# A change to a kernel

A Trainium2 kernel in Tile. Each change is traced through the code before it is run; then its result is given, and at the end why.

## The inputs

From the reference program:

~~~python
D_MODEL = 1024
BATCH = 1
SEQ = 128
DEPTH = 2
DEC_BATCH = 1
DEC_SEQ = 256
PAST_LEN = 128
GRID_W = 64
WIN_H = 8
WIN_W = 16
HEAD_DIM = 64
ATTN_WIDTH = D_MODEL // 2
N_HEADS = ATTN_WIDTH // HEAD_DIM
SGU_WIDTH = D_MODEL // 4
SGU_GROUPS = 4
SGU_GROUP_DIM = SGU_WIDTH // SGU_GROUPS
CHUNK = 128
FNET_WIDTH = D_MODEL // 4
FNET_GROUPS = 4
FNET_GROUP_DIM = FNET_WIDTH // FNET_GROUPS
N_BRANCH = 3
D_FF = 2816
N_MOD = 9
Q_BLOCK = 128
IN_SPLITS = [ATTN_WIDTH, 2 * ATTN_WIDTH, 3 * ATTN_WIDTH, 3 * ATTN_WIDTH + SGU_WIDTH,
             3 * ATTN_WIDTH + 2 * SGU_WIDTH, 3 * ATTN_WIDTH + 2 * SGU_WIDTH + FNET_WIDTH]
IN_COLS = IN_SPLITS[-1] + N_BRANCH * D_MODEL
MOD_SCALE = 0.3
RMS_EPS = 1e-6
NEG_INF = -1e30
kernel_name = 'hybrid_natten_sgu_fnet_macaron_step'
_drawn_inputs = setup_inputs
def setup_inputs(seed: int = 0) -> dict:
    key = jax.random.key(seed)
    ks = jax.random.split(key, 24)
    def nrm(k, shape, s):
        return jax.random.normal(k, shape, jnp.float32) * s
    return {
        'x_prompt': nrm(ks[0], (BATCH, SEQ, D_MODEL), 1.0),
        'x_sample': nrm(ks[1], (DEC_BATCH, DEC_SEQ, D_MODEL), 1.0),
        'cache_k': nrm(ks[2], (DEC_BATCH, DEPTH, PAST_LEN, N_HEADS, HEAD_DIM), 1.0),
        'cache_v': nrm(ks[3], (DEC_BATCH, DEPTH, PAST_LEN, N_HEADS, HEAD_DIM), 1.0),
        'c': nrm(ks[4], (DEC_BATCH, D_MODEL), 1.0),
        'c_ctx': nrm(ks[5], (D_MODEL,), 1.0),
        'w_mod': nrm(ks[6], (DEPTH, D_MODEL, N_MOD * D_MODEL), MOD_SCALE * D_MODEL ** -0.5),
        'b_mod': nrm(ks[7], (DEPTH, N_MOD * D_MODEL), 0.02),
        'g_norm': 1.0 + nrm(ks[8], (DEPTH, 3, D_MODEL), 0.02),
        'ffn_w_gate': nrm(ks[9], (DEPTH, 2, D_MODEL, D_FF), D_MODEL ** -0.5),
        'ffn_w_up': nrm(ks[10], (DEPTH, 2, D_MODEL, D_FF), D_MODEL ** -0.5),
        'ffn_w_down': nrm(ks[11], (DEPTH, 2, D_FF, D_MODEL), D_FF ** -0.5),
        'w_in': nrm(ks[12], (DEPTH, D_MODEL, IN_COLS), D_MODEL ** -0.5),
        'b_gate': nrm(ks[13], (DEPTH, N_BRANCH, D_MODEL), 0.02),
        'rpb': nrm(ks[14], (DEPTH, N_HEADS, 2 * WIN_H - 1, 2 * WIN_W - 1), 0.1),
        'sgu_norm': 1.0 + nrm(ks[15], (DEPTH, SGU_WIDTH), 0.02),
        'sgu_w': nrm(ks[16], (DEPTH, SGU_GROUPS, CHUNK, CHUNK), CHUNK ** -0.5),
        'sgu_b': nrm(ks[17], (DEPTH, SGU_GROUPS, CHUNK), 0.02),
        'p_attn': nrm(ks[18], (DEPTH, ATTN_WIDTH, D_MODEL), ATTN_WIDTH ** -0.5),
        'p_sgu': nrm(ks[19], (DEPTH, SGU_WIDTH, D_MODEL), SGU_WIDTH ** -0.5),
        'p_fnet': nrm(ks[20], (DEPTH, FNET_WIDTH, D_MODEL), FNET_WIDTH ** -0.5),
        'w_out': nrm(ks[21], (DEPTH, D_MODEL, D_MODEL), D_MODEL ** -0.5),
        'g_final': 1.0 + nrm(ks[22], (D_MODEL,), 0.02),
    }
def setup_inputs(seed=0):
    import zlib
    import numpy as np
    out = dict(_drawn_inputs(seed))
    spreads = {}
    factors = {'cache_k': 5.329,
     'cache_v': 4.448,
     'g_norm': 2.833,
     'b_gate': 8.0,
     'rpb': 64.0,
     'sgu_norm': 8.0,
     'sgu_b': 8.0,
     'g_final': 7.76}
    for name, (base, spread) in spreads.items():
        noise = np.random.default_rng([zlib.crc32(name.encode()), seed]).standard_normal(out[name].shape)
        drawn = base * np.exp(spread * noise) if base else spread * noise
        out[name] = __import__('jax').numpy.asarray(drawn.astype(out[name].dtype))
    for name, factor in factors.items():
        out[name] = (out[name] * factor).astype(out[name].dtype)
    return out
~~~

## The kernel

This version passes the check below. Parts that the changes do not touch are left out, as marked.

~~~python
from collections import deque
from contextlib import ExitStack
import numpy as np
import concourse.bass as bass
import concourse.tile as tile
from concourse import mybir
from concourse._compat import with_exitstack
F32 = mybir.dt.float32
F32R = mybir.dt.float32r
I32 = mybir.dt.int32
AF = mybir.ActivationFunctionType
ALU = mybir.AluOpType
AX = mybir.AxisListType
DM = 1024
NL = 2
DFF = 2816
NF = DFF // 128
NT = 384
# ... lines 19 to 35 left out
):
    nc = tc.nc
    PE, ACT, DVE, POOL, SP = nc.tensor, nc.scalar, nc.vector, nc.gpsimd, nc.sync
    const = ctx.enter_context(tc.tile_pool(name="const", bufs=1))
    hp = ctx.enter_context(tc.tile_pool(name="hp", bufs=1))
    zp = ctx.enter_context(tc.tile_pool(name="zp", bufs=1))
    rawp = ctx.enter_context(tc.tile_pool(name="rawp", bufs=2))
    hlp = ctx.enter_context(tc.tile_pool(name="hlp", bufs=NB))
    tmp = ctx.enter_context(tc.tile_pool(name="tmp", bufs=5))
    small = ctx.enter_context(tc.tile_pool(name="small", bufs=2))
    ps_mm = ctx.enter_context(tc.tile_pool(name="ps_mm", bufs=4, space=bass.MemoryType.PSUM))
    ps_a = ctx.enter_context(tc.tile_pool(name="ps_a", bufs=3, space=bass.MemoryType.PSUM))
    ps_m = ctx.enter_context(tc.tile_pool(name="ps_m", bufs=1, space=bass.MemoryType.PSUM))
# ... lines 49 to 52 left out
        return ps_a.tile([128, 512], F32, tag="a", name=name)
    def t384(name="t"):
        return tmp.tile([128, NT], F32, tag="t", name=name)
# ... lines 56 to 63 left out
    prow = [tmp.tile([128, 128], F32, tag="t", name=f"prow{l}") for l in range(NL)]
# ... lines 65 to 67 left out
    modt = [const.tile([128, 9, 8, 2], F32, name=f"modt{l}") for l in range(NL)]
# ... lines 69 to 85 left out
    def cond_setup():
        ps = abank("cT")
        pe_T(ps[:, 0:16], crow)
        th = small.tile([128, 16], F32, tag="cth", name="cth")
        ACT.activation(out=th, in_=ps[:, 0:16], func=AF.Tanh, scale=0.5)
        sl = small.tile([128, 16], F32, tag="csl", name="csl")
        DVE.scalar_tensor_tensor(out=sl, in0=th, scalar=1.0, in1=ps[:, 0:16], op0=ALU.add, op1=ALU.mult)
        for i in range(2):
            DVE.tensor_scalar(out=condT[:, :, i], in0=sl[:, 8 * i:8 * i + 8], scalar1=0.5, scalar2=None,
                              op0=ALU.mult)
    def pcol_setup(l):
        ps = abank("pT")
        pe_T(ps[:, 0:128], prow[l])
        DVE.tensor_copy(pcol[l], ps[:, 0:128])
        DVE.tensor_scalar(out=hbg[l], in0=pcol[l][:, 96:120], scalar1=0.5, scalar2=None, op0=ALU.mult)
    pending = []
    def flush():
# ... lines 103 to 112 stand in the diff
        for kk in range(2):
            for j in range(4):
                PE.matmul(acc[32 * j:32 * j + 32, 0:256], lhsT=condT[:, 2 * cc + kk, :],
                          rhs=raw[:, kk, j * 256:(j + 1) * 256],
                          start=(cc == 0 and kk == 0), stop=(cc == 3 and kk == 1))
        if cc == 3:
            flush()
            accs = small.tile([128, 256], F32, tag="accs", name="accs", bufs=1)
            ACT.copy(accs, acc[:, 0:256])
            def fin():
                ps = abank("msel")
                for t in range(2):
                    PE.matmul(ps[:, t * 8:t * 8 + 8], lhsT=accs[:, t * 128:(t + 1) * 128], rhs=sel,
                              start=True, stop=True)
                pv = ps[:, 0:16].rearrange("p (t j i) -> p t j i", t=2, j=4)
                mo = modt[l][:, seg].rearrange("p (j t) i -> p t j i", t=2)
                bo = pcol[l][:, seg * 8:seg * 8 + 8].rearrange("p (j t) -> p t j", t=2)
                for t in range(2):
                    DVE.tensor_tensor(out=mo[:, t], in0=pv[:, t],
                                      in1=bo[:, t].unsqueeze(2).to_broadcast([128, 4, 2]), op=ALU.add)
            pending.append(fin)
    modq = deque()
    mod_left = deque()
    def mod_half(pool, l, seg, hf):
        raws = {}
        accs = {}
        def load(cc):
            raws[cc] = pool.tile([128, 2, 512], F32, tag="mraw", name="mraw", bufs=2)
            c0 = seg * 1024 + hf * 512
            POOL.dma_start(out=raws[cc], in_=w_mod[l][cc * 256:(cc + 1) * 256, c0:c0 + 512]
                         .rearrange("(k p) m -> p k m", p=128))
        def mac(k, i):
            if k == 0 and i == 0:
                accs["d"] = pool.tile([128, 2, 512], F32, tag="macc", name="macc", bufs=1)
            acc = accs["d"]
            if k == 0:
                DVE.tensor_scalar(out=acc[:, i], in0=raws[0][:, 0], scalar1=condT[:, 0, i:i + 1], scalar2=None,
                                  op0=ALU.mult)
            else:
                DVE.scalar_tensor_tensor(out=acc[:, i], in0=raws[k // 2][:, k % 2], scalar=condT[:, k, i:i + 1],
                                         in1=acc[:, i], op0=ALU.mult, op1=ALU.add)
        def fin1():
            ps = ps_m.tile([128, 512], F32, tag="m", name="modacc")
            for i in range(2):
                for q in range(2):
                    j = 2 * i + q
                    PE.matmul(ps[32 * j:32 * j + 32, 0:256], lhsT=ones,
                              rhs=accs["d"][:, i, q * 256:(q + 1) * 256], start=True, stop=True)
            a = small.tile([128, 256], F32, tag="accs", name="accs", bufs=1)
            ACT.copy(a, ps[:, 0:256])
            accs["s"] = a
        def fin2():
# ... lines 165 to 168 left out
            mo = modt[l][:, seg, 4 * hf:4 * hf + 4, :].rearrange("p (q t) i -> p t i q", t=2)
            b0 = seg * 8 + 4 * hf
            bo = pcol[l][:, b0:b0 + 4].rearrange("p (q t) -> p t q", t=2)
            for t in range(2):
                DVE.tensor_tensor(out=mo[:, t], in0=ps[:, 4 * t:4 * t + 4].rearrange("p (i q) -> p i q", i=2),
                                  in1=bo[:, t].unsqueeze(1).to_broadcast([128, 2, 2]), op=ALU.add)
        ops = [lambda: (load(0), load(1))]
        for k in range(8):
            ops.append(lambda k=k: mac(k, 0))
            ops.append(lambda k=k: (mac(k, 1), load(k // 2 + 2) if k % 2 == 1 and k < 5 else None))
        return ops, fin1, fin2
    mod_done = set()
# ... lines 181 to 199 stand in the diff
                    continue
                else:
                    return
            op = modq.popleft()
            if op is not None:
                op()
    def mod_need(pool, l, seg):
        while not ((l, seg, 0) in mod_done and (l, seg, 1) in mod_done):
            if modq:
                op = modq.popleft()
                if op is not None:
                    op()
            elif mod_fin:
                mod_fin.pop()()
            else:
                mod_start(pool, mod_left.popleft())
    def mod_close():
        while modq:
            modq_op = modq.popleft()
            if modq_op is not None:
                modq_op()
        while mod_fin:
            mod_fin.pop()()
    mod_raws = {}
    def mod_load(pool, l, seg, q):
        raw = pool.tile([128, 8, 256], F32, tag="st", name="rawm")
        c0 = seg * 1024 + q * 256
        SP.dma_start(out=raw, in_=w_mod[l][:, c0:c0 + 256].rearrange("(k p) m -> p k m", p=128))
        mod_raws[l, seg, q] = raw
    def mod_cols(l, seg, q):
        raw = mod_raws.pop((l, seg, q))
        acc = ps_m.tile([128, 512], F32, tag="m", name="modacc")
        for k in (0, 2, 4, 6, 1, 3, 5, 7):
            j = k // 2
            PE.matmul(acc[32 * j:32 * j + 32, 0:256], lhsT=condT[:, k, :], rhs=raw[:, k, :],
                      start=(k % 2 == 0), stop=(k % 2 == 1))
        accs = small.tile([128, 256], F32, tag="accs", name="accs", bufs=1)
        ACT.copy(accs, acc[:, 0:256])
        ps = abank("msel")
        for t in range(2):
            PE.matmul(ps[:, 2 * t:2 * t + 2], lhsT=accs[:, t * 128:(t + 1) * 128], rhs=sel2, start=True, stop=True)
        b0 = seg * 8 + 2 * q
        DVE.tensor_tensor(out=modt[l][:, seg, 2 * q:2 * q + 2, :],
                          in0=ps[:, 0:4].rearrange("p (t i) -> p t i", t=2),
                          in1=pcol[l][:, b0:b0 + 2].unsqueeze(2).to_broadcast([128, 2, 2]), op=ALU.add)
    hT = [hp.tile([128, NT], F32, name=f"h{m}") for m in range(ND)]
    st = {}
    def square_acc(m):
        if m == 0:
            a = tmp.tile([128, NT], F32, tag="ssqa", name="ssqa", bufs=1)
            ACT.activation(out=a, in_=hT[m], func=AF.Square)
            st["acc"] = a
        else:
            s = t384("sq")
            ACT.activation(out=s, in_=hT[m], func=AF.Square)
            DVE.tensor_tensor(out=st["acc"], in0=st["acc"], in1=s, op=ALU.add)
    def rstd_tok():
        ps = abank("ssq")
# ... lines 258 to 261 left out
        DVE.tensor_scalar(out=v, in0=ps[:, 0:3], scalar1=1.0 / DM, scalar2=EPS, op0=ALU.mult, op1=ALU.add)
# ... lines 263 to 265 left out
    def norm_scale(l, n, ks=slice(0, 8)):
        if ks.start == 0:
            st["s"] = small.tile([128, 8, 2], F32, tag="sg", name="sg")
        s = st["s"]
        g = pcol[l][:, 72 + 8 * n + ks.start:72 + 8 * n + ks.stop]
        DVE.scalar_tensor_tensor(out=s[:, ks], in0=modt[l][:, 3 * n + 1, ks], scalar=1.0,
                                 in1=g.unsqueeze(2).to_broadcast([128, ks.stop - ks.start, 2]),
                                 op0=ALU.add, op1=ALU.mult)
    def hs_tile(l, n, m):
        if m == 0:
            st["hs"] = ([], [])
        s, sh = st["s"], modt[l][:, 3 * n, m, :]
        hi = zp.tile([128, NX], F32R, tag=f"zh{m}", name=f"xh{m}")
        for (a, b, i) in RG:
            ACT.activation(out=hi[:, a:b], in_=hT[m][:, a:b], func=AF.Copy, scale=s[:, m, i:i + 1])
        ACT.copy(hi[:, NT:NX], sh)
        lo = zp.tile([128, NX], F32R, tag=f"zl{m}", name=f"xl{m}")
        for (a, b, i) in RG:
            DVE.scalar_tensor_tensor(out=lo[:, a:b], in0=hT[m][:, a:b], scalar=s[:, m, i:i + 1],
                                     in1=hi[:, a:b].bitcast(F32), op0=ALU.mult, op1=ALU.subtract)
        DVE.tensor_tensor(out=lo[:, NT:NX], in0=sh, in1=hi[:, NT:NX].bitcast(F32), op=ALU.subtract)
        st["hs"][0].append(hi)
        st["hs"][1].append(lo)
    def rstd_row(r):
# ... lines 290 to 293 left out
        st["rb"] = tmp.tile([128, NT], F32, tag="rbs", name="rbs", bufs=1)
        ACT.copy(st["rb"], rb[:, 0:NT])
    def norm_z(l, n, ks):
# ... lines 297 to 300 left out
        def mul(k):
            t = ts[k] = t384("zt")
            if k % 4 == 3:
                for (a, b, i) in RG:
                    DVE.scalar_tensor_tensor(out=t[:, a:b], in0=hT[k][:, a:b], scalar=s[:, k, i:i + 1],
                                             in1=rb[:, a:b], op0=ALU.mult, op1=ALU.mult)
            else:
                DVE.tensor_tensor(out=t, in0=hT[k], in1=rb, op=ALU.mult)
        mul(ks[0])
        for n_, k in enumerate(ks):
            t = ts[k]
            sh = modt[l][:, 3 * n, k, :]
# ... lines 313 to 316 left out
            else:
                u = t384("zu")
                for (a, b, i) in RG:
                    ACT.activation(out=u[:, a:b], in_=t[:, a:b], func=AF.Identity,
                                   scale=s[:, k, i:i + 1], bias=sh[:, i:i + 1])
                ACT.copy(hi[:, 0:NT], u)
# ... lines 323 to 325 left out
            if k % 4 == 3:
                for (a, b, i) in RG:
                    DVE.scalar_tensor_tensor(out=lo[:, a:b], in0=t[:, a:b], scalar=sh[:, i:i + 1],
                                             in1=hi[:, a:b].bitcast(F32), op0=ALU.add, op1=ALU.subtract)
            else:
                DVE.tensor_tensor(out=lo[:, 0:NT], in0=u, in1=hi[:, 0:NT].bitcast(F32), op=ALU.subtract)
            st["z"][0].append(hi[:, 0:NT])
            st["z"][1].append(lo[:, 0:NT])
    def resid(m, ps, gate, nxt):
# ... lines 335 to 343 stand in the diff
            for i, ps in zip(ids, pss):
                mm3(ps[:, 0:NX], wk(i, k), xk(st["hs"], k), k == 0, k == ND - 1)
            if k == 2:
                r = rstd_tok()
# ... lines 348 to 354 left out
    def raw_fin(ps, x):
        b = small.tile([128, 2], F32, tag="rawb", name="rawb")
        DVE.tensor_copy(b, ps[:, NT:NX])
        DVE.tensor_tensor(out=x, in0=ps[:, 0:NT], in1=st["rb"], op=ALU.mult)
        for (a, c_, i) in RG:
            DVE.tensor_scalar(out=x[:, a:c_], in0=x[:, a:c_], scalar1=b[:, i:i + 1], scalar2=None, op0=ALU.add)
    def split(dst_pool, u, tag, shape=None, bufs=None):
        shape = shape or [128, NT]
        hi = dst_pool.tile(shape, F32R, tag=tag + "h", name=tag + "h")
        ACT.copy(hi, u)
        lo = dst_pool.tile(shape, F32R, tag=tag + "l", name=tag + "l")
        DVE.tensor_tensor(out=lo, in0=u, in1=hi.bitcast(F32), op=ALU.subtract)
        return hi, lo
    class Chunk:
        def __init__(self, shape, loads):
            self.shape, self.loads, self.raw = shape, loads, None
        def get(self):
            if self.raw is None:
                flat = rawp.tile([128, 2048], F32, tag="raw", name="raw")
                k, n = self.shape
                self.raw = flat[:, 0:k * n].rearrange("p (k n) -> p k n", k=k)
                for (k0, k1, src) in self.loads:
                    SP.dma_start(out=self.raw[:, k0:k1, :], in_=src.rearrange("(k p) m -> p k m", p=128))
            return self.raw
# ... lines 379 to 384 stand in the diff
            it = items[nsplit[0]]
            raw = it["chunk"].get()
            k0, k1, n0, n1 = it["view"]
            v = raw[:, k0:k1, n0:n1]
# ... lines 389 to 393 left out
            ACT.copy(wh, v)
# ... lines 395 to 397 left out
    def add_item(chunk, view):
        items.append({"chunk": chunk, "view": view})
        return len(items) - 1
    def add_unit(fn, ids=()):
        units.append((list(ids), fn))
    def mm3(ps, w, x, first, last):
        (wh, wl), (xh, xl) = w, x
        PE.matmul(ps, lhsT=wh, rhs=xh, start=first, stop=False)
        PE.matmul(ps, lhsT=wh, rhs=xl, start=False, stop=False)
        PE.matmul(ps, lhsT=wl, rhs=xh, start=False, stop=last)
    def mm3t(ps, x, w, first, last):
        (wh, wl), (xh, xl) = w, x
        PE.matmul(ps, lhsT=xh, rhs=wh, start=first, stop=False)
        PE.matmul(ps, lhsT=xh, rhs=wl, start=False, stop=False)
        PE.matmul(ps, lhsT=xl, rhs=wh, start=False, stop=last)
# ... lines 413 to 415 left out
    def xk(x, k):
        return x[0][k], x[1][k]
    def ffn(l, f, n, nxt, first=False):
        S = {}
# ... lines 420 to 443 stand in the diff
                pss = [mmbank() for _ in ids]
                pl = st["startpool"]
                for q in range(4):
                    mod_load(pl, l, 3 * n + 1, q)
# ... lines 448 to 464 left out
        def first_joint(ids):
            def run():
                pss = raw_joint(ids, l, n)
                xs = []
                for ps in pss:
                    x = t384("gx")
                    raw_fin(ps, x)
                    xs.append(x)
# ... lines 473 to 476 left out
        def joint(ids, evs):
            def run():
                pss = [mmbank() for _ in ids]
# ... lines 480 to 486 left out
        def single(i, m, ev):
            def run():
# ... lines 489 to 493 left out
                pop()
            return run
        for mp in range(NF // 2):
# ... lines 497 to 501 left out
            if mp == 0 and first:
                add_unit(start_joint(ig + iu), ig + iu)
            elif mp == 0:
                holds.add(ig[0] + 4)
                add_unit(first_joint(ig), ig)
                S["ju"] = iu
            elif mp == 1 and not first:
# ... lines 509 to 517 left out
        def down(i, m, kb, nk):
            def run():
# ... lines 520 to 524 left out
                for k in range(nk):
                    mm3(ps[:, 0:NT], wk(i, k), (S["hh"][kb + k], S["hl"][kb + k]),
                        kb + k == 0, kb + k == NF - 1)
                flush()
                if kb + nk == NF:
                    resid(m, ps, S["gate"], nxt)
                if m < 6:
                    pop()
            return run
        def gate():
            mod_need(S["pool"], l, 3 * n + 2)
            if nxt is not None:
                mod_need(S["pool"], nxt[0], 3 * nxt[1])
# ... lines 538 to 544 stand in the diff
        for mp in range(4):
            for (kb, nk) in ((0, 8), (8, 8), (16, 6)):
                cd = Chunk((nk, 256), [(0, nk, ffn_w_down[l, f][kb * 128:(kb + nk) * 128,
                                                                mp * 256:mp * 256 + 256])])
                for e in range(2):
# ... lines 550 to 555 left out
    def mixer(l, nxt):
        S = {}
        fills = deque()
        att = deque()
        def P(shape, dt, tag):
            return S["pool"].tile(shape, dt, tag=tag, name=tag)
# ... lines 562 to 579 stand in the diff
            for e in range(2):
                off = rpb.offset + l * 8 * 465 + (5 - e) * 31 - 48
                POOL.dma_start(out=rb[64 * e:64 * e + 64],
                               in_=bass.AP(rpb.tensor, off, [[1, 64], [465, 8], [1, 219]]))
            S["rb"] = rb
            wsr = tmp.tile([128, 4, 128], F32, tag="ws", name="wsr", bufs=1)
            POOL.dma_start(out=wsr, in_=sgu_w[l].rearrange("g p q -> p g q"))
            S["wsr"] = wsr
            d = P([128, 1536], F32, "D")
# ... lines 589 to 594 left out
            S["sgn"] = P([128, 256], F32, "g10")
            bsb = S["bsb"] = P([128, 2, 128], F32, "g11")
# ... lines 597 to 600 left out
            vc = P([128, 512], F32, "vc")
            POOL.dma_start(out=vc, in_=cache_v[0, l].rearrange("t h d -> t (h d)"))
            S["vc"] = vc
        def ws_T():
# ... lines 605 to 607 left out
            S["wsT"] = P([128, 4, 128], F32, "pt")
            DVE.tensor_copy(S["wsT"], ps.rearrange("p (g q) -> p g q", g=4))
            kc = tmp.tile([128, 512], F32, tag="ws", name="kc", bufs=1)
            POOL.dma_start(out=kc, in_=cache_k[0, l].rearrange("t h d -> t (h d)"))
            S["kc"] = kc
        def tm(c0, ev):
            ids = []
            for kh in range(2):
                ck = Chunk((4, 512), [(0, 4, w_in[l][kh * 512:(kh + 1) * 512, c0:c0 + 512])])
                for half in range(2):
                    ids.append(add_item(ck, (2 * half, 2 * half + 2, 0, 512)))
            def mk(j, i):
                def run():
                    if j == 0:
                        S["tm"] = [mmbank() for _ in range(3)]
# ... lines 623 to 636 left out
        def fm(c0, ncols, ev, skip=0):
            for cc in range(skip, ncols // 256):
                ck = Chunk((8, 256), [(0, 8, w_in[l][:, c0 + cc * 256:c0 + cc * 256 + 256])])
                for e in range(2):
                    i = add_item(ck, (0, 8, e * 128, e * 128 + 128))
                    def run(i=i, m=2 * cc + e):
# ... lines 643 to 649 left out
        def gelu2(x, out, n):
            x2 = t384("gx2")[:, 0:n]
            ACT.activation(out=x2, in_=x, func=AF.Square)
            w = t384("gw")[:, 0:n]
            DVE.tensor_scalar(out=w, in0=x2, scalar1=0.044715, scalar2=1.0, op0=ALU.mult, op1=ALU.add)
            DVE.tensor_tensor(out=w, in0=w, in1=x, op=ALU.mult)
            th = t384("gth")[:, 0:n]
            ACT.activation(out=th, in_=w, func=AF.Tanh, scale=GC)
            DVE.scalar_tensor_tensor(out=out, in0=th, scalar=1.0, in1=x, op0=ALU.add, op1=ALU.mult)
        def ev_vf(pss):
            S["fv"] = P([128, 3, 512], F32, "A")
            vs, f = S["fv"][:, :, 0:256], S["fv"][:, :, 256:512]
            ss = small.tile([128, 3], F32, tag="vss", name="vss")
            for t in range(3):
                ACT.copy(f[:, t], pss[t][:, 256:512])
            xs = [pss[t][:, 0:256] for t in range(3)]
            ws = [t384("gx2")[:, 0:256] for t in range(3)]
            for w, x in zip(ws, xs):
                ACT.activation(out=w, in_=x, func=AF.Square)
            for w, x in zip(ws, xs):
                DVE.tensor_scalar(out=w, in0=w, scalar1=0.044715, scalar2=1.0, op0=ALU.mult, op1=ALU.add)
                DVE.tensor_tensor(out=w, in0=w, in1=x, op=ALU.mult)
            for w in ws:
                ACT.activation(out=w, in_=w, func=AF.Tanh, scale=GC)
            for t in range(3):
                DVE.scalar_tensor_tensor(out=vs[:, t], in0=ws[t], scalar=1.0, in1=xs[t], op0=ALU.add, op1=ALU.mult)
            for t in range(3):
                ACT.activation(out=ws[t], in_=vs[:, t], func=AF.Square, accum_out=ss[:, t:t + 1])
            va = small.tile([128, 3], F32, tag="vva", name="vva")
            DVE.tensor_scalar(out=va, in0=ss, scalar1=0.25 / 256, scalar2=EPS, op0=ALU.mult, op1=ALU.add)
            vr = small.tile([128, 3], F32, tag="vrs", name="vrs")
            POOL.tensor_tensor(out=vr, in0=va, in1=mhalf[:, 0:3], op=ALU.pow)
            DVE.tensor_scalar(out=vr, in0=vr, scalar1=0.5, scalar2=None, op0=ALU.mult)
            for t in range(3):
                DVE.scalar_tensor_tensor(out=vs[:, t], in0=vs[:, t], scalar=vr[:, t:t + 1], in1=S["sgn"],
                                         op0=ALU.mult, op1=ALU.mult)
            for m in range(2):
                att.append(lambda m=m: fnet1(m))
            for m in range(2):
                att.append(lambda m=m: fnet2(m))
        def fnet1(m):
# ... lines 691 to 697 left out
            for q in range(2):
                x = P([128, NT], F32, f"ob{m}{'hl'[q]}")
                ACT.copy(x[:, 0:128], pa[:, q * 128:(q + 1) * 128])
                DVE.tensor_copy(x[:, 128:384], pb[:, q * 256:(q + 1) * 256])
                S["fx", m, q] = x
        def fnet2(m):
# ... lines 704 to 706 left out
            S.setdefault("oc", []).append(split(S["pool"], ps[:, 0:NT], f"oc{m}"))
        def ev_us(m, ps):
            if m == 0:
                S["u"] = P([128, 2, NT], F32, "B")
            gelu2(ps[:, 0:NT], S["u"][:, m], NT)
            if m == 1:
                att.append(sgu)
        def sgu():
            vs = S["fv"][:, :, 0:256]
            S["ob"] = []
            for gt in range(2):
                ps = abank("sg")
                for t in range(3):
                    for e in range(2):
# ... lines 721 to 723 left out
                mx = t384("sgm")
                DVE.tensor_tensor(out=mx.rearrange("p (t q) -> p t q", t=3),
                                  in0=ps[:, 0:NT].rearrange("p (t q) -> p t q", t=3),
                                  in1=S["bsb"][:, gt].unsqueeze(1).to_broadcast([128, 3, 128]), op=ALU.add)
                DVE.scalar_tensor_tensor(out=mx, in0=S["u"][:, gt], scalar=0.5, in1=mx,
                                         op0=ALU.mult, op1=ALU.mult)
                S["ob"].append(split(S["pool"], mx, f"ob{gt}"))
        def bias_build():
            tb = P([128, 8, 6, 64], F32, "tb")
            POOL.memset(tb, NEG)
            for hh in range(0, 8, 2):
                ps = abank("rev")
                PE.matmul(ps[:, 0:438], lhsT=rev, rhs=S["rb"][:, hh:hh + 2, :], start=True, stop=True)
                pv = ps[:, 0:438].rearrange("p (h x) -> p h x", h=2)
                for s in range(6):
                    DVE.copy_predicated(tb[:, hh:hh + 2, s, :], win.unsqueeze(1).to_broadcast([128, 2, 64]),
                                        pv[:, :, 31 * s:31 * s + 64])
            S["tb"] = tb
        def kc_T():
# ... lines 743 to 745 left out
            S["kcT"] = P([128, 4, 128], F32, "kcT")
            ACT.copy(S["kcT"], ps.rearrange("p (j q) -> p j q", j=4))
        def ev_q(m, ps):
            ACT.copy(S["q"][m], ps[:, 0:NT])
        def ev_k(m, ps):
            if m == 0:
                S["k"] = [P([128, NT], F32, f"k{j}") for j in range(4)]
            ACT.copy(S["k"][m], ps[:, 0:NT])
            if m == 0:
                att.append(kc_T)
                att.append(bias_build)
            if m == 3:
                att.append(k_out)
        def k_out():
# ... lines 760 to 762 left out
            ko = tmp.tile([128, 512], F32, tag="ws", name="ko", bufs=1)
            DVE.tensor_copy(ko, ps)
            POOL.dma_start(out=new_k[0, l].rearrange("t h d -> t (h d)"), in_=ko)
        def ev_v(pss):
            S["v"] = P([128, 3, 512], F32, "v")
            for t in range(3):
# ... lines 769 to 774 stand in the diff
            q0 = 128 + qt * 128
            ps = abank("S")
            PE.matmul(ps[:, 0:256], lhsT=S["q"][h // 2][rows(h), q0:q0 + 128],
                      rhs=S["k"][h // 2][rows(h), 128:384], start=True, stop=True)
            PE.matmul(ps[:, 256:384], lhsT=S["q"][h // 2][rows(h), q0:q0 + 128],
                      rhs=S["kcT"][rows(h), h // 2], start=True, stop=True)
            sc = t384("sc")
            tb = S["tb"][:, h].rearrange("p s k -> p (s k)")
            DVE.scalar_tensor_tensor(out=sc[:, 0:256], in0=ps[:, 0:256], scalar=0.125,
                                     in1=tb[:, (2 - 2 * qt) * 64:(2 - 2 * qt) * 64 + 256],
                                     op0=ALU.mult, op1=ALU.add)
            ACT.activation(out=sc[:, 256:384], in_=ps[:, 256:384], func=AF.Copy, scale=0.125)
            mx = small.tile([128, 1], F32, tag="mx", name="mx")
            DVE.reduce_max(out=mx, in_=sc, axis=AX.X)
            nm = small.tile([128, 1], F32, tag="nm", name="nm")
# ... lines 790 to 801 stand in the diff
            if qt == 0:
                S["pt", h] = S["pool"].tile([128, 3, 256], F32, tag=("B", "pt")[h % 2], name="pt")
            ACT.copy(S["pt", h][:, :, qt * 128:(qt + 1) * 128], ps[:, 0:384].rearrange("p (j q) -> p j q", j=3))
        def pv_sample(h):
            pt = S.pop(("pt", h))
# ... lines 807 to 810 left out
            for j in range(3):
                lhsT = S["v"][:, 1 + j, hs] if j < 2 else S["vc"][:, hs]
                PE.matmul(ps[rows(h), 0:256], lhsT=lhsT, rhs=pt[:, j], start=(j == 0), stop=(j == 2))
            if h % 2 == 1:
                j = h // 2
                ACT.copy(S["oa"][j][0][:, 128:384], ps[:, 0:256])
                DVE.tensor_tensor(out=S["oa"][j][1][:, 128:384], in0=ps[:, 0:256],
                                  in1=S["oa"][j][0][:, 128:384].bitcast(F32), op=ALU.subtract)
        def s_prompt(hg):
            ps = abank("Sp")
            for e in range(4):
                h = 2 * e + hg
                PE.matmul(ps[:, e * 128:(e + 1) * 128], lhsT=S["q"][h // 2][rows(h), 0:128],
                          rhs=S["k"][h // 2][rows(h), 0:128], start=True, stop=True)
            pv3 = ps.rearrange("p (e k) -> p e k", e=4)
            mx = small.tile([128, 4], F32, tag="mx4", name="mx4")
            DVE.reduce_max(out=mx, in_=pv3, axis=AX.X)
# ... lines 828 to 850 stand in the diff
                PE.matmul(ps[rows(h), e * 128:(e + 1) * 128],
                          lhsT=S["v"][:, 0, h * 64:(h + 1) * 64], rhs=ppt[:, e], start=True, stop=True)
            pv3 = ps[rows(hg)].rearrange("p (e q) -> p e q", e=4)
            oh, ol = S["oahl"]
            ACT.copy(oh[rows(hg), :, 0:128], pv3)
            DVE.tensor_tensor(out=ol[rows(hg), :, 0:128], in0=pv3, in1=oh[rows(hg), :, 0:128].bitcast(F32),
                              op=ALU.subtract)
        def plan_attention():
            oah, oal = P([128, 4, NT], F32R, "R"), P([128, 4, NT], F32R, "A")
            S["oahl"] = (oah, oal)
# ... lines 861 to 882 stand in the diff
                S["q"] = [P([128, NT], F32, f"q{j}") for j in range(4)]
                pss = raw_joint(ids, l, 1)
                loads()
                norm_z(l, 1, [4, 5, 6, 7])
                for m, ps in enumerate(pss):
                    raw_fin(ps, S["q"][m])
                att.append(ws_T)
# ... lines 890 to 892 left out
        holds.add(iq[0] + 4)
# ... lines 894 to 899 left out
        def ev_gate(br):
            def ev(m, ps):
                th = S["pool"].tile([128, NT], F32, tag=((f"q{m}" if m < 4 else f"k{m - 4}") if br == 0 else f"g{br}{m % 2}"), name="gth")
                ACT.activation(out=th, in_=ps[:, 0:NT], func=AF.Tanh, scale=0.5,
                               bias=hbg[l][:, br * 8 + m:br * 8 + m + 1])
                S["g", br, m] = th
# ... lines 906 to 919 left out
        def proj_bc(mp):
# ... lines 921 to 923 left out
            def run():
                wh, wl = items[i]["w"]
                for e in range(2):
# ... lines 927 to 929 left out
                    for br, src, k0 in ((1, S["ob"], 0), (2, S["oc"], 2)):
# ... lines 931 to 933 left out
                        ys.append(ps)
                    if m == 0:
                        S["acc"] = P([128, 4, NT], F32, "D")
                    elif m == 4:
                        S["acc45"] = P([128, 2, NT], F32, "acc45")
                    elif m == 6:
                        S["acc67"] = P([128, 2, NT], F32, "acc67")
                    acc = S["acc"][:, m] if m < 4 else S["acc45"][:, m - 4] if m < 6 else S["acc67"][:, m - 6]
                    DVE.scalar_tensor_tensor(out=acc, in0=S.pop(("g", 1, m)), scalar=1.0, in1=ys[0][:, 0:NT],
                                             op0=ALU.add, op1=ALU.mult)
                    t = t384("yc")
                    DVE.scalar_tensor_tensor(out=t, in0=S.pop(("g", 2, m)), scalar=1.0, in1=ys[1][:, 0:NT],
                                             op0=ALU.add, op1=ALU.mult)
                    DVE.tensor_tensor(out=acc, in0=acc, in1=t, op=ALU.add)
# ... lines 948 to 957 left out
        def drain():
            while att:
                att.popleft()()
            while fills:
                fills.popleft()()
# ... lines 963 to 965 left out
            DVE.tensor_scalar(out=g, in0=modt[l][:, 5], scalar1=0.5, scalar2=None, op0=ALU.mult)
            S["gate"] = g
            norm_scale(*nxt)
        add_unit(drain)
        def proj_a(mp):
# ... lines 971 to 973 left out
            def run():
                wh, wl = items[i]["w"]
                for e in range(2):
# ... lines 977 to 981 left out
                    t = t384("ya")
                    DVE.scalar_tensor_tensor(out=t, in0=S.pop(("g", 0, m)), scalar=1.0, in1=ps[:, 0:NT],
                                             op0=ALU.add, op1=ALU.mult)
                    DVE.tensor_tensor(out=t, in0=t, in1=S.pop(("acc", m)), op=ALU.add)
                    hi = P([128, NT], F32R, ("ob0h", "ob0l", "ob1h", "ob1l", "oc0h", "oc0l", "oc1h", "oc1l")[m])
                    ACT.copy(hi, t)
                    if m == 0:
                        S["ml"] = P([128, ND, NT], F32R, "tb")
                    lo = S["ml"][:, m]
                    DVE.tensor_tensor(out=lo, in0=t, in1=hi.bitcast(F32), op=ALU.subtract)
                    S["mixh"].append(hi)
                    S["mixl"].append(lo)
# ... lines 994 to 997 left out
        for mp in range(4):
            ck = Chunk((8, 256), [(0, 8, w_out[l][:, mp * 256:mp * 256 + 256])])
            ids = [add_item(ck, (0, 8, e * 128, e * 128 + 128)) for e in range(2)]
            def run(ids=ids, m0=2 * mp):
                pss = [mmbank() for _ in ids]
# ... lines 1003 to 1005 left out
                for e, ps in enumerate(pss):
                    resid(m0 + e, ps, S["gate"], nxt)
# ... lines 1008 to 1015 left out
    def load_x():
        es = st["startes"] = ExitStack()
        pl = st["startpool"] = es.enter_context(tc.tile_pool(name="st", bufs=9))
        xp = pl.tile([128, 1024], F32, tag="xp", name="xp", bufs=1)
# ... lines 1020 to 1025 left out
        for t in range(3):
            sq = pl.tile([128, 1024], F32, tag="xsq", name="xsq", bufs=1)
            ACT.activation(out=sq, in_=xt[t], func=AF.Square, accum_out=ss[:, t:t + 1])
        v = small.tile([128, 3], F32, tag="var", name="var")
        DVE.tensor_scalar(out=v, in0=ss, scalar1=1.0 / DM, scalar2=EPS, op0=ALU.mult, op1=ALU.add)
        r = st["r0"] = small.tile([128, 3], F32, tag="rstd", name="rstd")
        POOL.tensor_tensor(out=r, in0=v, in1=mhalf[:, 0:3], op=ALU.pow)
        for m in range(ND):
            ps = mmbank("xT")
            for t in range(3):
# ... lines 1036 to 1042 stand in the diff
        pcol_setup(1)
        POOL.dma_start(out=win, in_=k_win)
        POOL.dma_start(out=rev, in_=k_rev)
    add_unit(prologue)
    mod_left.extend((l, sg, hf) for l in range(NL) for sg in range(9) for hf in range(2) if l or sg > 1)
    ffn(0, 0, 0, (0, 1), first=True)
# ... lines 1049 to 1053 left out
    def final():
        r = rstd_tok()
        banks = [[mmbank("y0"), mmbank("y1")], [mmbank("y2"), mmbank("y3")], [abank("y4"), abank("y5")]]
        for m in range(ND):
            y = t384("y")
            DVE.tensor_scalar(out=y, in0=hT[m], scalar1=pcol[0][:, 120 + m:121 + m], scalar2=None, op0=ALU.mult)
            for t in range(3):
                pe_T(banks[t][m // 4][:, (m % 4) * 128:(m % 4) * 128 + 128], y[:, t * 128:(t + 1) * 128])
        for t in range(3):
            for q in range(2):
                o = rawp.tile([128, 512], F32, tag="raw", name="yo")
                if q == 0:
                    DVE.tensor_scalar(out=o, in0=banks[t][q], scalar1=r[:, t:t + 1], scalar2=None, op0=ALU.mult)
                else:
                    ACT.activation(out=o, in_=banks[t][q], func=AF.Copy, scale=r[:, t:t + 1])
                dst = y_prompt[0] if t == 0 else y_sample[0, (t - 1) * 128:t * 128]
                SP.dma_start(out=dst[:, q * 512:(q + 1) * 512], in_=o)
    add_unit(final)
    for ids, fn in units:
        if ids:
            ensure(ids[-1] + 1)
# ... lines 1075 to 1080 stand in the diff
_OUTS = [((1, 128, 1024), 'float32'), ((1, 256, 1024), 'float32'),
         ((1, 2, 128, 8, 64), 'float32'), ((1, 2, 128, 8, 64), 'float32')]
def _constants():
    ident = np.eye(128, dtype=np.float32)
    sel = np.zeros((128, 8), np.float32)
# ... lines 1086 to 1107 left out
def kernel(**inputs):
# ... lines 1109 to 1116 left out
    for name, a in srcs:
        arrays[f"in_{name}_dram"] = a
        args.append(nc.dram_tensor(f"in_{name}_dram", a.shape, _mybir.dt.from_np(a.dtype), kind="ExternalInput").ap())
    for i, (shape, dtype) in enumerate(_OUTS):
        dt = _mybir.dt.from_np(_np.dtype(dtype))
        args.append(nc.dram_tensor(f"out_{i}_dram", shape, dt, kind="ExternalOutput").ap())
# ... lines 1123 to 1126 left out
~~~

## The check

Each version is built for the chip and then run in the instruction-level simulator with its race detector on. The run must end, and the outputs must be finite and agree with the reference within bounds. A version can fail by a data race, a semaphore race, a deadlock, NaN or inf, wrong values, a read of memory that it has not written, or a refusal by the build. The simulator fills memory that was never written with NaN and refuses most reads of bytes that still belong to an earlier tile. Tile gives a tile its slot at its first write; tiles of one tag take their slots in the order in which the code first writes them, while other ready work may be reordered; a deadlock over slots is found when the kernel is built.

## Change 1, to the kernel above

~~~diff
--- before.py
+++ after.py
@@ -103,10 +103,13 @@
         while pending:
             pending.pop(0)()
     modacc = {}
-    def mod_chunk(l, seg, cc):
-        raw = rawp.tile([128, 2, 1024], F32, tag="raw", name="rawm")
+    mod_rawc = {}
+    def mod_chunk_load(l, seg, cc):
+        raw = mod_rawc[l, seg, cc] = rawp.tile([128, 2, 1024], F32, tag="raw", name="rawm")
         SP.dma_start(out=raw, in_=w_mod[l][cc * 256:(cc + 1) * 256, seg * 1024:(seg + 1) * 1024]
                      .rearrange("(k p) m -> p k m", p=128))
+    def mod_chunk(l, seg, cc):
+        raw = mod_rawc.pop((l, seg, cc))
         if cc == 0:
             modacc[0] = ps_m.tile([128, 512], F32, tag="m", name="modacc")
         acc = modacc[0]
@@ -181,19 +184,18 @@
     mod_fin = []
     def mod_start(pool, half):
         ops, fin1, fin2 = mod_half(pool, *half)
-        modq.extend(ops[:4])
+        modq.extend(ops[:8])
         modq.append(lambda: [f() for f in (mod_fin and [mod_fin.pop()] or [])])
-        modq.extend(ops[4:])
-        modq.extend([None] * 3)
-        modq.append(fin1)
-        def later():
+        modq.extend(ops[8:])
+        modq.extend([None] * 8)
+        def last():
             fin2()
             mod_done.add(half)
-        modq.append(lambda: mod_fin.append(later))
+        modq.append(lambda: (fin1(), mod_fin.append(last)))
     def mod_pop(pool, n, left):
         for j in range(n):
             if not modq:
-                if mod_left and left - j >= 24:
+                if mod_left and left - j >= 27:
                     mod_start(pool, mod_left.popleft())
                 elif mod_fin:
                     mod_fin.pop()()
@@ -335,9 +337,9 @@
         for (a, b, i) in RG:
             DVE.scalar_tensor_tensor(out=hT[m][:, a:b], in0=ps[:, a:b], scalar=gate[:, m, i:i + 1],
                                      in1=hT[m][:, a:b], op0=ALU.mult, op1=ALU.add)
-        square_acc(m)
+        later.append(lambda: square_acc(m))
         if nxt is not None:
-            hs_tile(*nxt, m)
+            later.append(lambda: hs_tile(*nxt, m))
     def raw_joint(ids, l, n):
         pss = [abank("raw") for _ in ids]
         for k in range(ND):
@@ -379,6 +381,7 @@
     items = []
     units = []
     holds = set()
+    later = []
     nsplit = [0]
     def ensure(n):
         while nsplit[0] < min(n, len(items)) and nsplit[0] not in holds:
@@ -420,24 +423,24 @@
         def open_pool():
             S["es"] = ExitStack()
             S["pool"] = S["es"].enter_context(tc.tile_pool(name="ffn", bufs=1))
-        S["left"] = 3 * (44 - (4 if first else 6) + 18)
+        S["left"] = 4 * (44 - (4 if first else 6) + 18)
         mod_done.update((0, sg, hf) for sg in range(2) for hf in range(2))
         def pop():
-            mod_pop(S["pool"], 3, S["left"])
-            S["left"] -= 3
+            later.append(lambda left=S["left"]: mod_pop(S["pool"], 4, left))
+            S["left"] -= 4
         S["hh"], S["hl"] = [None] * NF, [None] * NF
         if not first:
             add_unit(open_pool)
         def ev_g(m, ps):
-            th = t384("th")
-            ACT.activation(out=th, in_=ps[:, 0:NT], func=AF.Tanh, scale=0.5)
             a = S["pool"].tile([128, NT], F32, tag=f"ga{m % 2}", name="ga")
-            DVE.scalar_tensor_tensor(out=a, in0=th, scalar=1.0, in1=ps[:, 0:NT], op0=ALU.add, op1=ALU.mult)
+            ACT.activation(out=a, in_=ps[:, 0:NT], func=AF.Silu)
             S["a", m] = a
         def ev_u(m, ps):
             u = t384("hu")
             DVE.tensor_tensor(out=u, in0=S.pop(("a", m)), in1=ps[:, 0:NT], op=ALU.mult)
-            S["hh"][m], S["hl"][m] = split(S["pool"], u, f"f{m}")
+            def fin():
+                S["hh"][m], S["hl"][m] = split(S["pool"], u, f"f{m}")
+            later.append(fin)
         def start_joint(ids):
             def run():
                 rstd_row(st["r0"])
@@ -538,7 +541,7 @@
                 mod_need(S["pool"], nxt[0], 3 * nxt[1] + 1)
             flush()
             g = small.tile([128, 8, 2], F32, tag="gq", name="gq")
-            DVE.tensor_scalar(out=g, in0=modt[l][:, 3 * n + 2], scalar1=0.25, scalar2=None, op0=ALU.mult)
+            DVE.tensor_scalar(out=g, in0=modt[l][:, 3 * n + 2], scalar1=0.5, scalar2=None, op0=ALU.mult)
             S["gate"] = g
             if nxt is not None:
                 norm_scale(*nxt)
@@ -562,18 +565,20 @@
         def afill(n=1):
             for _ in range(n):
                 if att:
-                    att.popleft()()
-                elif fills:
-                    fills.popleft()()
+                    later.append(att.popleft())
+                if fills:
+                    later.append(fills.popleft())
         def start():
             S["es"] = ExitStack()
             S["pool"] = S["es"].enter_context(tc.tile_pool(name="mix", bufs=1))
+            segs = []
             for sg in (5, 6, 7):
                 due = [hf for hf in range(2) if (l, sg, hf) in mod_left]
                 for hf in due:
                     mod_left.remove((l, sg, hf))
                 if due:
-                    fills.extend(mc(l, sg))
+                    segs.append(sg)
+            S["fills"] = mc(l, *segs)
         add_unit(start)
         def loads():
             rb = P([128, 8, 219], F32, "R")
@@ -769,6 +774,7 @@
                 ACT.copy(S["v"][:, t], pss[t])
             POOL.dma_start(out=new_v[0, l].rearrange("t h d -> t (h d)"), in_=S["v"][:, 0])
             plan_attention()
+            fills.extend(S["fills"])
         def rows(h):
             return slice(64 * (h % 2), 64 * (h % 2) + 64)
         def s_sample(h, qt):
@@ -790,12 +796,14 @@
             DVE.tensor_scalar(out=nm, in0=mx, scalar1=-1.0, scalar2=None, op0=ALU.mult)
             sm = small.tile([128, 1], F32, tag="sm", name="sm")
             ACT.activation(out=sc, in_=sc, func=AF.Exp, bias=nm, accum_out=sm)
+            S["p", h, qt] = (sc, sm)
+        def n_sample(h, qt):
+            sc, sm = S["p", h, qt]
             rs = small.tile([128, 1], F32, tag="rs", name="rs")
             DVE.reciprocal(rs, sm)
             DVE.tensor_scalar(out=sc, in0=sc, scalar1=rs, scalar2=None, op0=ALU.mult)
-            S["p", h, qt] = sc
         def t_sample(h, qt):
-            sc = S.pop(("p", h, qt))
+            sc, _ = S.pop(("p", h, qt))
             ps = abank("pT")
             for j in range(3):
                 pe_T(ps[:, j * 128:(j + 1) * 128], sc[:, j * 128:(j + 1) * 128])
@@ -828,23 +836,28 @@
             nm = small.tile([128, 4], F32, tag="nm4", name="nm4")
             DVE.tensor_scalar(out=nm, in0=mx, scalar1=-0.125, scalar2=None, op0=ALU.mult)
             sm = small.tile([128, 4], F32, tag="sm4", name="sm4")
-            pr = tmp.tile([128, 4, 128], F32, tag="ws", name="pr", bufs=1)
+            if hg == 0:
+                pr = tmp.tile([128, 4, 128], F32, tag="ws", name="pr", bufs=1)
+            else:
+                pr = P([128, 4, 128], F32, "tb")
             for e in range(4):
                 ACT.activation(out=pr[:, e], in_=pv3[:, e], func=AF.Exp, bias=nm[:, e:e + 1], scale=0.125,
                                accum_out=sm[:, e:e + 1])
+            S["pp", hg] = (pr, sm)
+        def n_prompt(hg):
+            pr, sm = S["pp", hg]
             rs = small.tile([128, 4], F32, tag="rs4", name="rs4")
             DVE.reciprocal(rs, sm)
             DVE.tensor_tensor(out=pr, in0=pr, in1=rs.unsqueeze(2).to_broadcast([128, 4, 128]), op=ALU.mult)
-            S["pp", hg] = pr
         def t_prompt(hg):
-            pr = S.pop(("pp", hg))
+            pr, _ = S.pop(("pp", hg))
             ps = abank("ppT")
             for e in range(4):
                 pe_T(ps[:, e * 128:(e + 1) * 128], pr[:, e])
-            S["ppt"] = S["pool"].tile([128, 4, 128], F32, tag="B", name="prt")
-            ACT.copy(S["ppt"], ps.rearrange("p (e q) -> p e q", e=4))
+            S["ppt", hg] = S["pool"].tile([128, 4, 128], F32, tag=("B", "pt")[hg], name="prt")
+            ACT.copy(S["ppt", hg], ps.rearrange("p (e q) -> p e q", e=4))
         def pv_prompt(hg):
-            ppt = S.pop("ppt")
+            ppt = S.pop(("ppt", hg))
             ps = abank("pvp")
             for e in range(4):
                 h = 2 * e + hg
@@ -861,22 +874,26 @@
             S["oa"] = [(oah[:, j], oal[:, j]) for j in range(4)]
             order = [(h, qt) for h in range(8) for qt in range(2)]
             stages = [lambda h=h, qt=qt: s_sample(h, qt) for h, qt in order]
+            norms = [lambda h=h, qt=qt: n_sample(h, qt) for h, qt in order]
             trans = [lambda h=h, qt=qt: t_sample(h, qt) for h, qt in order]
             for hg in range(2):
                 stages.append(lambda hg=hg: s_prompt(hg))
+                norms.append(lambda hg=hg: n_prompt(hg))
                 trans.append(lambda hg=hg: t_prompt(hg))
             n = len(stages)
-            for u in range(n + 2):
+            for u in range(n + 4):
                 def step(u=u):
-                    w = u - 2
+                    w = u - 4
                     if 0 <= w < 16 and w % 2 == 1:
                         pv_sample(w // 2)
                     if 16 <= w < 18:
                         pv_prompt(w - 16)
+                    if 0 <= u - 1 < n:
+                        norms[u - 1]()
                     if u < n:
                         stages[u]()
-                    if 0 <= u - 1 < n:
-                        trans[u - 1]()
+                    if 0 <= u - 2 < n:
+                        trans[u - 2]()
                 att.append(step)
         def q_joint(ids):
             def run():
@@ -1036,7 +1053,13 @@
                 pe_T(ps[:, t * 128:(t + 1) * 128], xt[t][:, m * 128:(m + 1) * 128])
             DVE.tensor_copy(hT[m], ps[:, 0:NT])
     def mc(l, *segs):
-        return [lambda l=l, s=s, q=q: mod_chunk(l, s, q) for s in segs for q in range(4)]
+        todo = [(l, s, q) for s in segs for q in range(4)]
+        def step(i):
+            if i:
+                mod_chunk(*todo[i - 1])
+            if i < len(todo):
+                mod_chunk_load(*todo[i])
+        return [lambda i=i: step(i) for i in range(len(todo) + 1)]
     def prologue():
         load_x()
         pcol_setup(0)
@@ -1075,6 +1098,8 @@
         fn()
         if ids:
             ensure(ids[-1] + 1 + NB)
+        while later:
+            later.pop(0)()
 _INS = ['x_prompt', 'x_sample', 'cache_k', 'cache_v', 'c', 'c_ctx', 'w_mod', 'b_mod', 'g_norm',
         'ffn_w_gate', 'ffn_w_up', 'ffn_w_down', 'w_in', 'b_gate', 'rpb', 'sgu_norm', 'sgu_w', 'sgu_b',
         'p_attn', 'p_sgu', 'p_fnet', 'w_out', 'g_final']
~~~

### Trace

1. Hunks in order.
- `mod_chunk` splits into `mod_chunk_load` (DMA into `rawp` tag "raw", bufs=2) and `mod_chunk` (matmuls into `ps_m` tag "m").
- `mod_start`: previous `fin2` after 8 ops, 8 `None` pads, `fin1` joined with the `mod_fin` append; threshold 27.
- `resid`: `square_acc` and `hs_tile` go to a new list `later`.
- `ffn`: 4 pops per unit, deferred; `ev_g` uses `AF.Silu`; `split` in `ev_u` deferred; gate factor 0.25 to 0.5.
- `afill`: defers, and takes one of `att` and one of `fills`.
- `start` stores `S["fills"] = mc(l, *segs)`; `ev_v` moves it into `fills`.
- `n_sample`, `n_prompt` split off; `pr` for hg 1 takes tag "tb"; `ppt` takes "B" or "pt".
- `plan_attention`: norm at u-1, transpose at u-2, pv at u-4.
- `mc` loads one step ahead of use.
- The unit loop drains `later` after `ensure`.

2. Silu and the gate. The old `a` was `(tanh(x/2)+1)*x`, which is 2·silu(x). The new `a` is silu(x). The factor doubles from 0.25 to 0.5, so the product is unchanged. Input is PSUM, or in `first_joint` the SBUF tile `x`, and output SBUF, all legal for ACT. The Trainium skill ("ScalarE: Activation LUTs") lists `Silu` as an activation and states that the back end places a table load before each activation that needs one.

3. Late binding in `resid`. Each call has its own `m` and `nxt`, so the lambdas keep the right values. In the first `w_out` unit `later` holds square(m0), hs(m0), square(m0+1), hs(m0+1); the other units queue square(m), hs(m) for one m each, in rising m. `square_acc(0)` still makes "ssqa" first. `raw_joint` and `final` read these in later units, after the drain. `split` for the last m is drained before the first `down` unit reads `S["hh"]`. In `pop`, `left=S["left"]` binds before the decrement, as the direct call did.

4. Deferred work after a pool closes? `down` calls `pop()` only `if m < 6`, so the last units queue no `mod_pop`. `hs_tile` uses `zp` and `square_acc` uses `tmp`, both open for the whole kernel. The closing units are left out.

5. `mod_start` count. `ops` has 1+16 = 17 entries. New queue: 8+1+9+8+1 = 27, equal to the threshold. Old: 4+1+13+3+1+1 = 23 against 24, a margin of one pop for the final `fin2`; now a half started at exactly 27 would leave that `fin2` to `mod_close`. "accs" has bufs=1: `fin2` of half A is entry 8 of half B, and `fin1` of B is entry 26, so the read precedes the next write. In `mod_need`, `mod_fin` is popped before a new `mod_start`.

6. Attention pipeline, n = 18, u = 0..21. Order inside a step: pv(u-4), norm(u-1), stage(u), trans(u-2).
- `sc` (tag "t", bufs=5): written at u, last read at u+2. While stage(u) writes, sc(u-2), sc(u-1), sc(u) are live: 3 slots, 2 spare for `yc`. `gelu2`, which runs before the attention steps, holds x2, w, th, but x2 is dead once w is written, so 2 suffice there.
- `sm` bufs=2: sm(u-1) is read by the norm in step u before sm(u) is written. `sm4` behaves alike at u = 16, 17.
- `pt`: head h is written at u = 2h+2 and 2h+3, read by pv at w = 2h+1, u = 2h+5. Head h+2 takes the same tag at u = 2h+6. For h = 0: read at 5, rewritten at 6.
- `ppt` 0, tag "B": written at u = 18; head 6 ("B") is read at u = 17. `ppt` 1, tag "pt": written at u = 19 by trans, after pv_sample(7) at the head of that same step. Both are read at u = 20, 21.
- `pr` 1, tag "tb": written at u = 17; the bias `tb` is last read by `s_sample` at u = 15. Its last read is u = 19; `S["ml"]` takes "tb" in `proj_a`, after `drain`. 2048 bytes fit in a 12288-byte slot.
- In the attention steps `ps_a` banks are each consumed within the function that takes them, except pv_sample, whose bank is read only at odd h. Its allocation is left out. If held from u = 2h+5 to 2h+7, the other users share 2 banks, each freed by its own readers.

7. `raw` slots with split loads. Tag "raw" has 2 slots, shared with weight chunks. Step i runs `mod_chunk(i-1)` and then loads M_i, so M_i now holds a slot across at least one unit boundary. Sequence: unit U's `later` loads M0. Loop for U+1: `ensure`, `fn`, `ensure(ids[-1]+1+NB)`, then `later` emits the matmuls that read M0. Between load and use, `ensure` may open weight chunks. One chunk W alone fits the second slot. Does W2 need a slot while W and M0 are held?

8. Items are split in order, `items[nsplit[0]]`, so all splits of W are written before the first of W2. W2's DMA can take W's slot once those splits finish. A split needs an `hlp` slot, freed by matmuls of a unit at or before the current one, since `ensure` runs at most NB ahead. Those matmuls precede `mod_chunk` in program order and do not depend on it. The reverse case: M1's load with W half split. M0 is released by matmuls written just before the load. So in program order at most one M and one W are live: 2 slots. The condition is that every `mod_chunk(i-1)` is written without a third live raw tile, which `step` gives.

9. `ps_m` and "accs". `acc` is held from cc 0 to cc 3. Fills start only at `ev_v` and `drain` empties them. At cc 3, `flush()` runs the previous `fin` before a new "accs" write. The last `fin` needs a flush before `norm_scale(*nxt)` reads `modt` in `drain`; that point, ahead of the `modt[l][:, 5]` read, is left out (963 to 965), and the printed `flush()` and the `fills` loop stand unchanged around it. Entries popped into `later` run at the end of their unit, before the `drain` unit. With `segs` empty, `mc` returns one step that does nothing.

10. Deferred `att` order. Entries leave `att` in order and run in order. `ws_T` creates `kc` before `kc_T`; `k_out` releases "ws" before `pr` 0 at u = 16. Deferral moves `sgu`, reader of "A" and "B", to the end of its popping unit. If `ev_v` ran in a unit before `sgu`, no conflict follows: `oal` ("A") is first written by pv at u = 7 and "B" at u = 2, both behind `sgu` in `att`. `oah` ("R") follows `bias_build` likewise.

11. Space. No new tag or larger shape appears; `th` is dropped.

12. Weighing. No certain fault was found. The possible ones, ranked: a slot deadlock on "raw" or "t" at build, then a missing flush before the `modt` read, both depending partly on lines left out. The riskiest new access is the held "raw" tile, closed by `if i: mod_chunk(*todo[i - 1])` standing before `mod_chunk_load`. The forecast is a pass, with deadlock the main alternative.

Verdict before the run: it passes the check (chance of passing: 66 in 100).

### Result

The version passed the check.

## Why change 1 passed

A near version deadlocked:

~~~text
DeadlockException: Deadlock detected!
Tile pr_4834 (needed by I-4835, InstActivation from kernel.py::839) is waiting for a slot of tag 'ws' of pool 'tmp' (bufs=1); all of that tag's slots are held by pr_4775.
Tile ppT_4880 (needed by I-4881, InstMatmult from kernel.py::85) is waiting for a slot of tag 'a' of pool 'ps_a' (bufs=3); all of that tag's slots are held by Sp_4824, pT_4842, pv_4820.
Tile raw_4967 (needed by I-4968, InstDMACopy from kernel.py::379) is waiting for a slot of tag 'raw' (without tag= or offset=, a tile's tag is its name) of pool 'rawp' (bufs=2); all of that tag's slots are held by raw_4874, rawm_3809.
[cut]
~~~

From that version to this one (the hunks that bear on the fault; 9 others are left out):

~~~diff
--- before.py
+++ after.py
@@ -835,14 +837,19 @@
             DVE.tensor_scalar(out=nm, in0=mx, scalar1=-0.125, scalar2=None, op0=ALU.mult)
             sm = small.tile([128, 4], F32, tag="sm4", name="sm4")
-            pr = S["pool"].tile([128, 4, 128], F32, tag=("wsp", "A2")[hg], name="pr") if False else tmp.tile([128, 4, 128], F32, tag="ws", name="pr", bufs=1)
+            if hg == 0:
+                pr = tmp.tile([128, 4, 128], F32, tag="ws", name="pr", bufs=1)
+            else:
+                pr = P([128, 4, 128], F32, "tb")
             for e in range(4):
                 ACT.activation(out=pr[:, e], in_=pv3[:, e], func=AF.Exp, bias=nm[:, e:e + 1], scale=0.125,
                                accum_out=sm[:, e:e + 1])
+            S["pp", hg] = (pr, sm)
+        def n_prompt(hg):
+            pr, sm = S["pp", hg]
             rs = small.tile([128, 4], F32, tag="rs4", name="rs4")
             DVE.reciprocal(rs, sm)
             DVE.tensor_tensor(out=pr, in0=pr, in1=rs.unsqueeze(2).to_broadcast([128, 4, 128]), op=ALU.mult)
-            S["pp", hg] = pr
         def t_prompt(hg):
-            pr = S.pop(("pp", hg))
+            pr, _ = S.pop(("pp", hg))
             ps = abank("ppT")
             for e in range(4):
~~~

The weakest place is the prompt tile `pr`. With `trans[u - 2]()`, `s_prompt(0)` writes at u = 16 and `s_prompt(1)` at u = 17, while `t_prompt(0)` reads the first `pr` only at u = 18. Two `pr` tiles are live at once, and tag "ws" has `bufs=1`. The line `pr = P([128, 4, 128], F32, "tb")` gives the second its own slot, last read by `s_sample` at u = 15.

The near version kept both in "ws". Its message shows the waits and the holders; the links between them are read from the code. `pr_4834` waits for `pr_4775`, whose release needs the transposes into `ppT_4880`. That tile waits for one of three "a" banks. `Sp_4824` is freed only by the `Exp` into `pr_4834`. `pv_4820` is likely head 6's bank, read only at u = 19. `pT_4842` likely waits on its `ACT.copy` behind the stalled `Exp`. The "raw" wait is likely downstream; the message is cut.

The original kernel also kept both in "ws". There `trans[u - 1]` and `w = u - 2` put `pv_sample(7)` and `t_prompt(0)` in step 17, which likely left a bank free for `ppT`.

The deciding rule comes from the code and the message: a `bufs=1` tag whose holder is last used by a read frees its slot only once the holder's readers have run, so those readers must be able to get the slots they need while the waiter keeps what it holds (here the waiting `Exp` likely also holds up the `ACT.copy` that frees `pT_4842`). Behaviour on the chip: not run.

The trace in hindsight. One side remark was wrong, and it did not bear on the verdict. Step 9 cited a printed `flush()` around the `modt[l][:, 5]` read, but none is printed in `drain`. Step 6 decided it: the `pr` 1 line showed "tb" free after u = 15, 2048 bytes in a 12288-byte slot. It did not say why "ws" would no longer serve, and step 12 ranked the held "raw" tile as riskiest, whereas the cycle in the near version runs through "ws" and "a", with "raw" also listed as waiting.

Steps 4, 9 and 10 rested on left-out lines, step 8 on the left-out split code, and step 6 on the left-out `pv_sample` allocation. The near message, with `pv_4820` holding a bank, supports that last guess. The pass settles the doubts over "raw" and "t" slots and over the flush before `modt` is read in `drain`.

To carry over. When a change lengthens the lag between a pipeline stage and its reader, recount for every tag, including the `bufs=1` ones used only in the last steps, how many tiles are live at once. Where a write must wait for a slot, check that the holder's readers can still get the PSUM bank they need.
